# A change to a kernel

A Trainium2 kernel in Tile. Each change is traced through the code before it is run; then its result is given, and at the end why.

## The inputs

From the reference program:

~~~python
D_MODEL = 1024
BATCH = 1
SEQ = 512
DEPTH = 1
GDN_HEADS = 4
GDN_HEAD_DIM = 128
GDN_WIDTH = GDN_HEADS * GDN_HEAD_DIM
GDN_CONV = 4
GDN_CHUNK = 64
DIL_HEADS = 8
DIL_HEAD_DIM = 64
DIL_WIDTH = DIL_HEADS * DIL_HEAD_DIM
DIL_PATTERNS = ((128, 1), (512, 4), (2048, 16))
BAND_BLOCK = 128
MIX_WIDTH = GDN_WIDTH + DIL_WIDTH
IN_COLS = 3 * GDN_WIDTH + GDN_WIDTH + 2 * GDN_HEADS + 3 * DIL_WIDTH
D_FF = 2816
FFN_CONV = 3
EPS = 1e-6
DEPTH_2 = 2
GRID_W = 64
CTX_LEN = 256
EXPAND = 2
D_INNER = EXPAND * D_MODEL
HG_HEAD_DIM = 128
HG_HEADS = D_INNER // HG_HEAD_DIM
HG_STREAMS = 5
FT_GROUPS = 8
FT_GROUP_DIM = D_INNER // FT_GROUPS
CHUNK = 64
N_MIXERS = 2
N_HGRN = (DEPTH_2 + 1) // 2
N_FOURIER = DEPTH_2 // 2
_drawn_inputs = setup_inputs
def setup_inputs(seed=0):
    out = dict(first_inputs(seed))
    for name, value in second_inputs(seed + 1).items():
        if name != "x":
            out[name + "_2"] = value
    return out
def setup_inputs(seed=0):
    import zlib
    import numpy as np
    out = dict(_drawn_inputs(seed))
    spreads = {}
    factors = {'norm1_w': 3.5,
     'gdn_norm_w': 6.387,
     'norm2_w': 4.152,
     'final_norm_w': 2.822,
     'ctx_2': 8.0,
     'c_ctx_2': 8.0,
     'ada_b_2': 5.586,
     'norm_g_2': 3.419,
     'hg_lb_logits_2': 6.839,
     'hg_norm_g_2': 6.336}
    for name, (base, spread) in spreads.items():
        noise = np.random.default_rng([zlib.crc32(name.encode()), seed]).standard_normal(out[name].shape)
        drawn = base * np.exp(spread * noise) if base else spread * noise
        out[name] = __import__('jax').numpy.asarray(drawn.astype(out[name].dtype))
    for name, factor in factors.items():
        out[name] = (out[name] * factor).astype(out[name].dtype)
    return out
~~~

## The kernel

This version passes the check below. Parts that the changes do not touch are left out, as marked.

~~~python
from contextlib import ExitStack
import concourse.bass as bass
import concourse.tile as tile
from concourse import mybir
from concourse._compat import with_exitstack
F32 = mybir.dt.float32
F32R = mybir.dt.float32r
I32 = mybir.dt.int32
U32 = mybir.dt.uint32
AF = mybir.ActivationFunctionType
ALU = mybir.AluOpType
PSUM = bass.MemoryType.PSUM
P = 128
T = 512
TB = 4
D = 1024
KD = 8
TC = 256
EPS = 1e-6
FF_GROUPS = (5, 5, 4, 4, 4)
N_FF = 22
VEC = {}
# ... lines 23 to 30 left out
VEC_N = _off
CST_N = 576
OUT_SHAPE = (512, 1024)
def sub_ap(t, off, dims):
    return bass.AP(t.tensor, t.offset + off, [list(t.ap[0])] + [list(d) for d in dims])
@with_exitstack
def hybrid_kernel(ctx: ExitStack, tc: tile.TileContext, A: dict, out: bass.AP, dbg=None):
    nc = tc.nc
    act, dve, pool, pe = nc.scalar, nc.vector, nc.gpsimd, nc.tensor
    const = ctx.enter_context(tc.tile_pool(name="const", bufs=1))
    acts = ctx.enter_context(tc.tile_pool(name="acts", bufs=1))
    sm = ctx.enter_context(tc.tile_pool(name="sm", bufs=4))
    wk = ctx.enter_context(tc.tile_pool(name="wk", bufs=2))
    psp = ctx.enter_context(tc.tile_pool(name="psp", bufs=2, space=PSUM))
    pst = ctx.enter_context(tc.tile_pool(name="pst", bufs=2, space=PSUM))
    drp = ctx.enter_context(tc.tile_pool(name="drp", bufs=1, space=bass.MemoryType.DRAM))
    std = [drp.tile([P, 256], F32, name=f"std{h}") for h in range(16)]
    bg = ExitStack()
    adp = bg.enter_context(tc.tile_pool(name="adp", bufs=1, side="right"))
    def dump(name, ap):
        if dbg is not None and name in dbg:
            nc.sync.dma_start(dbg[name], ap)
    call = const.tile([P, CST_N + VEC_N + 512], F32, name="call")
# ... lines 54 to 57 left out
    def V(name, i=0, n=1):
        o, w = VEC[name]
        return vec[:, o + i:o + i + n]
    ident = cst[:, 0:128]
    ones = cst[:, 128:256]
    triu = cst[:, 256:384]
    def cmask(l):
        return cst[:, 384 + 32 * l:416 + 32 * l]
    def pt():
        return pst.tile([P, T], F32, name="pt", tag="pt")
    def v4(ap):
        return ap.rearrange("p (a b) -> p a b", a=TB)
    def b4(ap):
        return ap.unsqueeze(1).broadcast_to([P, TB, ap.shape[-1]])
    def col4(ap):
        return ap.unsqueeze(2).broadcast_to([P, ap.shape[-1], 128])
    def rsqrt(src, n, scale, eps, name):
        v = sm.tile([P, n], F32, name=name + "_v", tag=f"rs_v{n}")
        y = sm.tile([P, n], F32, name=name + "_y", tag=f"rs_y{n}")
        u = sm.tile([P, n], F32, name=name + "_u", tag=f"rs_u{n}")
        dve.tensor_scalar(v, src, float(scale), float(eps), ALU.mult, ALU.add)
        dve.tensor_scalar(y.bitcast(I32), v.bitcast(I32), 1, None, ALU.logical_shift_right)
        dve.tensor_scalar(y.bitcast(I32), y.bitcast(I32), -1, 0x5F3759DF, ALU.mult, ALU.add)
        for _ in range(3):
            dve.tensor_tensor(u, y, y, ALU.mult)
            dve.scalar_tensor_tensor(u, u, -0.5, v, ALU.mult, ALU.mult)
            dve.scalar_tensor_tensor(y, u, 1.5, y, ALU.add, ALU.mult)
        return y
    def bcast_rows(cols, ps=None):
        dg = wk.tile([P, TB, 128], F32, name="dg", tag="dg")
        dve.tensor_tensor(dg, b4(ident), col4(cols), ALU.mult)
        ps = pt() if ps is None else ps
        pe.matmul(ps, ones, dg.rearrange("p a b -> p (a b)"), start=True, stop=True)
        return ps
    def split(src, hi, lo, bias=None):
        if bias is None:
            act.activation(hi, src, AF.Copy)
            dve.tensor_tensor(lo, src, hi.bitcast(F32), ALU.subtract)
        else:
            act.activation(hi, src, AF.Identity, bias=bias)
            dve.scalar_tensor_tensor(lo, src, bias, hi.bitcast(F32), ALU.add, ALU.subtract)
    wst = {}
    def wload(src, n=1024, pre="w"):
        wp, nb = wst["pool"], wst["bufs"] if pre == "w" else 2
        w = []
        for i in range(0, n, 512):
            m = min(512, n - i)
            raw = wp.tile([P, m], F32, name="wraw", tag=pre + "raw", bufs=nb)
            nc.sync.dma_start(raw, src[:, i:i + m])
            hi = wp.tile([P, m], F32R, name="whi", tag=pre + "hi", bufs=nb)
            lo = wp.tile([P, m], F32R, name="wlo", tag=pre + "lo", bufs=nb)
            act.activation(hi, raw, AF.Copy)
            pool.tensor_tensor(lo, raw, hi.bitcast(F32), ALU.subtract)
            w.append((hi, lo))
        return w
    def wk_(w, k):
        s = slice((k % 4) * 128, (k % 4 + 1) * 128)
        return w[k // 4][0][:, s], w[k // 4][1][:, s]
    def mm3(ps, whi, wlo, hhi, hlo, first, last):
        pe.matmul(ps, whi, hhi, start=first, stop=False)
        pe.matmul(ps, whi, hlo, start=False, stop=False)
        pe.matmul(ps, wlo, hhi, start=False, stop=last)
    def proj(w, hhi, hlo, nk=KD, n=T, tag="pp"):
        ps = psp.tile([P, T], F32, name=tag, tag="pp")
        for k in range(nk):
            mm3(ps[:, 0:n], *wk_(w, k), hhi[k], hlo[k], k == 0, k == nk - 1)
        return ps
    def norm_cols(xs):
        acc = [wk.tile([P, T], F32, name=f"nacc{j}", tag="cv") for j in range(2)]
        for k in range(KD):
# ... lines 128 to 130 left out
            else:
                sq = wk.tile([P, T], F32, name="nsq", tag="nsq")
                act.activation(sq, xs[k], AF.Square)
                (dve if k % 2 else pool).tensor_tensor(a, a, sq, ALU.add)
        ps = pt()
# ... lines 136 to 139 left out
    def norm2_rows(xs, wcol):
        acc = wk.tile([P, T], F32, name="nacc", tag="cv")
        acw = wk.tile([P, T], F32, name="nacw", tag="cv")
        act.activation(acc, xs[0], AF.Square)
        act.activation(acw, xs[0], AF.Square, scale=wcol(0))
        for k in range(1, KD):
            sq = wk.tile([P, T], F32, name="nsq", tag="nsq")
            act.activation(sq, xs[k], AF.Square)
            dve.tensor_tensor(acc, acc, sq, ALU.add)
            sw = wk.tile([P, T], F32, name="nsw", tag="th")
            act.activation(sw, xs[k], AF.Square, scale=wcol(k))
            pool.tensor_tensor(acw, acw, sw, ALU.add)
        ps = pt()
        for j, a in enumerate((acc, acw)):
            for b in range(TB):
                pe.matmul(ps[:, j * TB + b:j * TB + b + 1], a[:, b * 128:(b + 1) * 128], ones[:, 0:1], start=True, stop=True)
        r1 = rsqrt(ps[:, 0:TB], TB, 1.0 / D, EPS, "n1")
        m2 = sm.tile([P, TB], F32, name="m2", tag="qsc")
# ... lines 158 to 163 left out
    def norm_split(xs, wcol, hhi, hlo, shcol=None):
        rb = bcast_rows(norm_cols(xs))
        for k in range(KD):
            h = wk.tile([P, T], F32, name="nh", tag="nsq")
            dve.scalar_tensor_tensor(h, xs[k], wcol(k), rb, ALU.mult, ALU.mult)
            split(h, hhi[k], hlo[k], None if shcol is None else shcol(k))
    def act_pair(nk=KD, n=T, nm="h"):
        return [[acts.tile([P, n], F32R, name=f"{nm}{c}{k}", tag=f"a{c}{k}", bufs=1) for k in range(nk)] for c in ("hi", "lo")]
    hvec = aux[:, 0:181]
    dve.tensor_scalar(hvec[:, 0:181], vec[:, VEC["conv"][0]:VEC["conv"][0] + 181], 0.5, None, ALU.mult)
    b1 = ExitStack()
    wst.update(pool=b1.enter_context(tc.tile_pool(name="wpa", bufs=2)), bufs=4)
    yp = b1.enter_context(tc.tile_pool(name="yp", bufs=1))
    ap_ = b1.enter_context(tc.tile_pool(name="ap", bufs=1))
    gp = b1.enter_context(tc.tile_pool(name="gp", bufs=1))
    x0 = [yp.tile([P, T], F32, name=f"x0_{k}", tag=f"y{k}") for k in range(KD)]
    bar = gp.tile([P, 64], F32, name="bar")
# ... lines 181 to 185 left out
    atab = ap_.tile([P, T], F32, name="atab")
    nc.sync.dma_start(atab, A["atab"])
    hhi, hlo = act_pair()
    for k in range(KD):
        act.activation(hhi[k], x0[k], AF.Copy, scale=V("norm1", k))
        dve.scalar_tensor_tensor(hlo[k], x0[k], V("norm1", k), hhi[k].bitcast(F32), ALU.mult, ALU.subtract)
    r1b = gp.tile([P, T], F32, name="r1b")
    act.activation(r1b, bcast_rows(norm_cols(x0)), AF.Copy)
    y32 = [yp.tile([P, T], F32, name=f"y{k}", tag=f"y{k}") for k in range(KD)]
    bahi = gp.tile([P, 64], F32R, name="bahi")
    balo = gp.tile([P, 64], F32R, name="balo")
# ... lines 197 to 200 left out
    ba = gp.tile([P, T], F32, name="ba", tag="kn", bufs=2)[0:8]
    dve.tensor_tensor(ba, pba[0:8], r1b[0:8], ALU.mult)
    pg = pt()
    for b in range(TB):
        pe.transpose(pg[:, b * 8:b * 8 + 8], ba[:, b * 128:(b + 1) * 128], ident[0:8, 0:8])
    gates = gp.tile([P, TB, 8], F32, name="gates")
    dve.tensor_copy(gates, pg[:, 0:32].rearrange("p (a b) -> p a b", a=TB))
    def gt(name):
        return gp.tile([P, TB, 4], F32, name=name)
    beta = gt("beta")
    act.activation(beta, gates[:, :, 0:4], AF.Tanh, scale=0.5)
    dve.tensor_scalar(beta, beta, 0.5, 0.5, ALU.mult, ALU.add)
    aa = gt("aa")
    dve.tensor_tensor(aa, gates[:, :, 4:8], V("dtb", 0, 4).unsqueeze(1).broadcast_to([P, TB, 4]), ALU.add)
    na = gt("na")
    dve.scalar_tensor_tensor(na, aa, -1.0, aa, ALU.mult, ALU.min)
    ey = gt("ey")
    act.activation(ey, na, AF.Exp)
    zz = gt("zz")
    dve.tensor_scalar(zz, ey, 2.0, None, ALU.add)
    dve.reciprocal(zz, zz)
    dve.tensor_tensor(zz, zz, ey, ALU.mult)
# ... lines 223 to 226 left out
    for m in (13, 11, 9, 7, 5, 3, 1):
        dve.tensor_tensor(sp, sp, z2, ALU.mult)
        dve.tensor_scalar(sp, sp, 1.0 / m, None, ALU.add)
    dve.scalar_tensor_tensor(sp, sp, 2.0, zz, ALU.mult, ALU.mult)
    dve.scalar_tensor_tensor(sp, aa, 0.0, sp, ALU.max, ALU.add)
    ea = gp.tile([P, 4], F32, name="ea")
    act.activation(ea, V("alog", 0, 4), AF.Exp)
    gg = gt("gg")
    dve.scalar_tensor_tensor(gg, sp, -1.0, ea.unsqueeze(1).broadcast_to([P, TB, 4]), ALU.mult, ALU.mult)
    pgc = pt()
    ggf = gg.rearrange("p a b -> p (a b)")
    pe.matmul(pgc[:, 0:16], triu, ggf, start=True, stop=True)
    pge = pt()
    pe.matmul(pge[:, 0:16], ones, ggf, start=True, stop=True)
    def v16(ap):
        return ap.rearrange("p (a b) -> p a b", a=TB)
    gc = gt("gc")
    dve.tensor_copy(gc, v16(pgc[:, 0:16]))
    gam = gt("gam")
    act.activation(gam, gc, AF.Exp)
    gend = gt("gend")
    act.activation(gend, v16(pge[:, 0:16]), AF.Exp)
    kec = gt("kec")
    dve.tensor_tensor(kec, v16(pge[:, 0:16]), gc, ALU.subtract)
    act.activation(kec, kec, AF.Exp)
    dve.tensor_tensor(kec, kec, beta, ALU.mult)
    dump("gc", gc)
    def conv_silu(ps, ci, dst):
        w = lambda i: hvec[:, ci * 4 + i:ci * 4 + i + 1]
        x = wk.tile([P, T], F32, name="cx", tag="nsq")
        dve.tensor_tensor(x, ps, r1b, ALU.mult)
        cv = wk.tile([P, T], F32, name="cv", tag="cv")
        act.activation(cv, x, AF.Copy, scale=w(3))
        for s in (1, 2, 3):
            dve.scalar_tensor_tensor(cv[:, s:], x[:, 0:T - s], w(3 - s), cv[:, s:], ALU.mult, ALU.add)
        th = wk.tile([P, T], F32, name="th", tag="th")
        act.activation(th, cv, AF.Tanh)
        dve.scalar_tensor_tensor(dst, th, 1.0, cv, ALU.add, ALU.mult)
    def silu2(ps, dst):
        th = wk.tile([P, T], F32, name="th", tag="th")
        act.activation(th, ps, AF.Tanh, scale=0.5)
        dve.scalar_tensor_tensor(dst, th, 1.0, ps, ALU.add, ALU.mult)
    def g512(name, tag, bufs=1):
        return gp.tile([P, T], F32, name=name, tag=tag, bufs=bufs)
    def pp():
        return psp.tile([P, T], F32, name="pp", tag="pp")
    def gdn_in(h):
# ... lines 274 to 277 left out
        tg = wk.tile([P, TB, 128], F32, name="tg", tag="dg")
        dve.tensor_tensor(tg, b4(triu), col4(gg[:, :, h]), ALU.mult)
        gr = pp()
        pe.matmul(gr, ones, tg.rearrange("p a b -> p (a b)"), start=True, stop=True)
        E = g512("E", "E")
        for b in range(TB):
            s = slice(b * 128, (b + 1) * 128)
            dve.tensor_scalar(E[:, s], gr[:, s], gc[:, b, h:h + 1], 0.0, ALU.subtract, ALU.min)
        act.activation(E, E, AF.Exp)
        qd = g512("qd", "qd", 2)
        act.activation(qd, gr, AF.Exp)
        for b in range(TB):
            s = slice(b * 128, (b + 1) * 128)
            dve.scalar_tensor_tensor(E[:, s], E[:, s], beta[:, b, h:h + 1], triu, ALU.mult, ALU.mult)
        pstat = pp()
        for j, s in enumerate((q, k)):
            sq = wk.tile([P, T], F32, name="nsq", tag="nsq")
            act.activation(sq, s, AF.Square)
            for b in range(TB):
                pe.matmul(pstat[:, j * 4 + b:j * 4 + b + 1], sq[:, b * 128:(b + 1) * 128], ones[:, 0:1], start=True, stop=True)
        rs = rsqrt(pstat[:, 0:8], 8, 1.0, EPS, "l2")
        qsc = sm.tile([P, TB], F32, name="qsc", tag="qsc")
        dve.tensor_scalar(qsc, rs[:, 0:4], 128.0 ** -0.5, None, ALU.mult)
        rkb = bcast_rows(rs[:, 4:8], pp())
        kn = g512("kn", "kn", 2)
        dve.tensor_tensor(kn, k, rkb, ALU.mult)
        pkk = pp()
        for b in range(TB):
            s = slice(b * 128, (b + 1) * 128)
            pe.matmul(pkk[:, s], kn[:, s], kn[:, s], start=True, stop=True)
        LT = g512("LT", "LT", 2)
        dve.tensor_tensor(LT, pkk, E, ALU.mult)
        pqk = pp()
        for b in range(TB):
            s = slice(b * 128, (b + 1) * 128)
            pe.matmul(pqk[:, s], kn[:, s], q[:, s], start=True, stop=True)
        at = g512("at", "at", 2)
        dve.tensor_tensor(at, pqk, E, ALU.mult)
# ... lines 316 to 322 left out
    def ptp(h):
        return pt() if h % 2 == 0 else ps1.tile([P, T], F32, name="pt1", tag="pt1")
    def gdn_rec(h, kn, v, qd, at, LT, zs, qsc):
        pkt = ptp(h)
        for b in range(TB):
            s = slice(b * 128, (b + 1) * 128)
            pe.transpose(pkt[:, s], kn[:, s], ident)
        kg = g512("kg", f"kg{h % 2}")
        ke = g512("ke", f"ke{h % 2}")
        for b in range(TB):
            s = slice(b * 128, (b + 1) * 128)
            act.activation(kg[:, s], pkt[:, s], AF.Copy, scale=gam[:, b, h:h + 1])
            act.activation(ke[:, s], pkt[:, s], AF.Copy, scale=kec[:, b, h:h + 1])
        pvt = ptp(h)
        for b in range(TB):
            s = slice(b * 128, (b + 1) * 128)
            pe.transpose(pvt[:, s], v[:, s], ident)
        vt = g512("vt", f"vt{h % 2}")
        act.activation(vt, pvt, AF.Copy)
        M = g512("M", f"M{h % 2}")
        pool.memset(M, 0.0)
        N = g512("N", f"N{h % 2}")
        Mc = gp.tile([P, 128], F32, name="Mc", tag=f"Mc{h % 2}")
        Lc = gp.tile([P, 128], F32, name="Lc", tag=f"Lc{h % 2}")
        lt = gp.tile([P, 4, 128], F32, name="lt", tag=f"lt{h % 2}")
        for r in range(0, 128, 32):
            act.activation(v4(Lc)[r:r + 32], v4(LT)[r:r + 32, :, r:r + 32], AF.Copy)
        l0 = gp.tile([P, 128], F32, name="l0", tag="l0")
# ... lines 351 to 353 left out
        pool.tensor_tensor(
            lt.rearrange("p l (a b) -> p l a b", a=TB),
            v4(Lc).unsqueeze(1).broadcast_to([P, 4, TB, 32]),
            cst[:, 416:544].rearrange("p (l b) -> p l b", l=4).unsqueeze(2).broadcast_to([P, 4, TB, 32]), ALU.mult)
        def small(ps, a, b_):
            for b in range(TB):
                for r in range(0, 128, 32):
                    q_, c = slice(r, r + 32), slice(b * 32, b * 32 + 32)
                    pe.matmul(ps[q_, c], a[q_, c], b_[q_, c], start=True, stop=True)
        for l in range(1, 5):
            pa = ptp(h)
            small(pa, lt[:, l - 1], N)
            a = g512("Aa", f"Aa{h % 2}")
            act.activation(a[:, 0:128], pa[:, 0:128], AF.Copy)
            pm = ptp(h)
            small(pm, a, Mc)
# ... lines 370 to 372 left out
        pool.memset(N6[0:32, :, 32:64], 0.0)
        pa = ptp(h)
        for b in range(TB):
            for r in (0, 64):
                c = slice(b * 32, b * 32 + 32)
                pe.matmul(pa[r + 32:r + 64, c], LT[r:r + 32, b * 128 + r + 32:b * 128 + r + 64], N[r:r + 32, c], start=True, stop=True)
        a = g512("Aa", f"Aa{h % 2}")
        act.activation(a[32:64, 0:128], pa[32:64, 0:128], AF.Copy)
        dve.tensor_copy(a[96:128, 0:128], pa[96:128, 0:128])
        pm = ptp(h)
        for b in range(TB):
            for r in (0, 64):
                q_, c = slice(r + 32, r + 64), slice(b * 32, b * 32 + 32)
                pe.matmul(pm[r:r + 32, c], a[q_, c], Mc[q_, c], start=True, stop=True)
            q_ = slice(32, 64)
            pe.matmul(pm[q_, c], Mc[q_, c], a[q_, c], start=True, stop=True)
        for r in (0, 32):
            act.activation(N6[r:r + 32, :, r:r + 32], v4(N[:, 0:128])[r:r + 32], AF.Copy)
        for r in range(0, 128, 32):
            pool.tensor_copy(v4(M)[r:r + 32, :, r:r + 32], v4(Mc)[r:r + 32])
        dve.tensor_scalar(N6[32:64, :, 0:32], v4(pm[:, 0:128])[32:64], -1.0, None, ALU.mult)
        for r in (0, 64):
            dve.tensor_scalar(v4(M)[r:r + 32, :, r + 32:r + 64], v4(pm[:, 0:128])[r:r + 32], -1.0, None, ALU.mult)
        pa = ptp(h)
        for b in range(TB):
            c = slice(b * 64, b * 64 + 64)
            pe.matmul(pa[64:128, c], LT[0:64, b * 128 + 64:b * 128 + 128], N[0:64, 128 + b * 64:192 + b * 64], start=True, stop=True)
        a = g512("Aa", f"Aa{h % 2}")
        act.activation(a[64:128, 0:256], pa[64:128, 0:256], AF.Copy)
        pm = ptp(h)
        for b in range(TB):
            c = slice(b * 64, b * 64 + 64)
            pe.matmul(pm[0:64, c], a[64:128, c], M[64:128, b * 128 + 64:b * 128 + 128], start=True, stop=True)
        dve.tensor_scalar(v4(M)[0:64, :, 64:128], pm[0:64, 0:256].rearrange("p (a b) -> p a b", a=TB), -1.0, None, ALU.mult)
        puv = ptp(h)
        for b in range(TB):
            s = slice(b * 128, (b + 1) * 128)
            pe.matmul(puv[:, s], M[:, s], vt[:, s], start=True, stop=True)
        uv = g512("uv", f"N{h % 2}")
        act.activation(uv, puv, AF.Copy)
        pwk = ptp(h)
        for b in range(TB):
            s = slice(b * 128, (b + 1) * 128)
            pe.matmul(pwk[:, s], kg[:, s], M[:, s], start=True, stop=True)
        wkT = g512("wkT", f"Aa{h % 2}")
        act.activation(wkT, pwk, AF.Copy)
        o = g512("o", f"kg{h % 2}")
        oss = sm.tile([P, TB], F32, name="oss", tag="oss")
        S = None
        for b in range(TB):
            s = slice(b * 128, (b + 1) * 128)
            if b:
                pw = ptp(h)
                pe.matmul(pw[:, 0:128], wkT[:, s], S, start=True, stop=True)
                dve.tensor_tensor(uv[:, s], uv[:, s], pw[:, 0:128], ALU.subtract)
            po = ptp(h)
            pe.matmul(po[:, 0:128], at[:, s], uv[:, s], start=True, stop=b == 0)
            if b:
                pe.matmul(po[:, 0:128], qd[:, s], S, start=False, stop=True)
            if b < TB - 1:
                pS = ptp(h)
                pe.matmul(pS[:, 0:128], ke[:, s], uv[:, s], start=True, stop=True)
                Sn = gp.tile([P, 128], F32, name="S", tag=f"S{h % 2}", bufs=3)
                if b == 0:
                    dve.tensor_copy(Sn, pS[:, 0:128])
                else:
                    dve.scalar_tensor_tensor(Sn, S, gend[:, b, h:h + 1], pS[:, 0:128], ALU.mult, ALU.add)
                S = Sn
            act.activation(o[:, s], po[:, 0:128], AF.Copy, scale=qsc[:, b:b + 1])
            osq = wk.tile([P, 128], F32, name="osq", tag="osq", bufs=1)
            dve.tensor_tensor_reduce(osq, o[:, s], o[:, s], 1.0, 0.0, ALU.mult, ALU.add, oss[:, b:b + 1])
        ro = rsqrt(oss, TB, 1.0 / 128, EPS, "or")
        pot = ptp(h)
        for b in range(TB):
            s = slice(b * 128, (b + 1) * 128)
            act.activation(o[:, s], o[:, s], AF.Copy, scale=ro[:, b:b + 1])
            pe.transpose(pot[:, s], o[:, s], ident)
        dve.scalar_tensor_tensor(y32[h], pot, hvec[:, 180:181], zs, ALU.mult, ALU.mult)
    ps1 = b1.enter_context(tc.tile_pool(name="ps1", bufs=2, space=PSUM))
    psa = b1.enter_context(tc.tile_pool(name="psa", bufs=2, space=PSUM))
    def pa():
        return psa.tile([P, T], F32, name="pa", tag="pa")
    def attn_score(q, k, i, e):
        r = slice(64 * e, 64 * e + 64)
        n = 128 * (i + 1)
        c0 = 384 - 128 * i
        ps = pa()
        pe.matmul(ps[:, 0:n], q[r, i * 128:n], k[r, 0:n], start=True, stop=True)
        pr = ap_.tile([P, T], F32, name="pr", tag="pr", bufs=2)
        mx = sm.tile([P, 1], F32, name="mx", tag="mx")
        dve.tensor_tensor_reduce(pr[:, 0:n], ps[:, 0:n], atab[:, c0:512], -0.125, 3.0e38, ALU.add, ALU.min, mx)
        den = sm.tile([P, 1], F32, name="den", tag="den")
        act.activation(pr[:, 0:n], pr[:, 0:n], AF.Exp, scale=-1.0, bias=mx, accum_out=den)
        dve.reciprocal(den, den)
        dg = ap_.tile([P, 128], F32, name="adg", tag="adg", bufs=2)
        dve.tensor_scalar(dg, ident, den, None, ALU.mult)
        return pr, dg
    def attn_trans(pr, dg, i):
        n = 128 * (i + 1)
        pT = pa()
        for j in range(i + 1):
            pe.matmul(pT[:, j * 128:(j + 1) * 128], pr[:, j * 128:(j + 1) * 128], dg, start=True, stop=True)
        PT = ap_.tile([P, T], F32, name="PT", tag="PT", bufs=2)
        act.activation(PT[:, 0:n], pT[:, 0:n], AF.Copy)
        return PT
    def attn_pv(p, vt, PT, i, e):
        r = slice(64 * e, 64 * e + 64)
        po = pa()
        for j in range(i + 1):
            pe.matmul(po[r, 0:128], vt[:, j * 128 + 64 * e:j * 128 + 64 * e + 64], PT[:, j * 128:(j + 1) * 128], start=j == 0, stop=j == i)
        act.activation(y32[4 + p][r, i * 128:(i + 1) * 128], po[r, 0:128], AF.Copy)
    def attn_pair(p):
        q = ap_.tile([P, T], F32, name="aq", tag="aq")
        k = ap_.tile([P, T], F32, name="ak", tag="ak")
        v = ap_.tile([P, T], F32, name="av", tag="pr", bufs=2)
        for d, ci in ((q, 16 + p), (k, 20 + p), (v, 24 + p)):
            ps = pa()
            pmm(wload(A["w_in"][ci], pre="a"), hhi, hlo, ps)
            dve.tensor_tensor(d, ps, r1b, ALU.mult)
        pv = pa()
        for b in range(TB):
            s = slice(b * 128, (b + 1) * 128)
            pe.transpose(pv[:, s], v[:, s], ident)
        vt = ap_.tile([P, T], F32, name="avt", tag="avt")
        act.activation(vt, pv, AF.Copy)
        units = [(i, e) for i in range(TB) for e in range(2)]
        sc, tr = {}, {}
        for u in range(len(units) + 2):
            if u < len(units):
                sc[u] = attn_score(q, k, *units[u])
            if 1 <= u <= len(units):
                tr[u - 1] = attn_trans(*sc[u - 1], units[u - 1][0])
            if u >= 2:
                attn_pv(p, vt, tr[u - 2], *units[u - 2])
    mod = aux[:, 184:280].rearrange("p (a b) -> p a b", b=2)
    gsc = aux[:, 280:304].rearrange("p (a b) -> p a b", b=8)
    lbt = aux[:, 304:496].rearrange("p (a b) -> p a b", b=32)
    def bpt():
        return cps.tile([P, T], F32, name="cpt", tag="cpt")
    def lbc(j, d, h):
        return lbt[:, j, d * 16 + h:d * 16 + h + 1]
    def silu_ev(ps, dst):
        th = wk.tile([P, T], F32, name="th", tag="th")
        act.activation(th, ps, AF.Tanh, scale=0.5)
        act.activation(dst, ps, AF.Copy)
        dve.scalar_tensor_tensor(dst, th, 1.0, dst, ALU.add, ALU.mult)
    def gate_f(ps, th, d, h, f, k):
        act.activation(th, ps, AF.Tanh, scale=0.5)
        act.activation(f, th, AF.Identity, scale=lbc(4, d, h), bias=lbc(3, d, h))
        act.activation(k, th, AF.Identity, scale=lbc(5, d, h), bias=lbc(4, d, h))
    def adaln_init():
        sc = adp.tile([P, 8, 32], F32, name="sc")
        th = adp.tile([P, 16], F32, name="adth")
        act.activation(th, V("c", 0, 16), AF.Tanh, scale=0.5)
        dve.scalar_tensor_tensor(th, th, 1.0, V("c", 0, 16), ALU.add, ALU.mult)
        dve.memset(sc, 0.0)
        for m in range(2):
            dve.tensor_scalar(sc[:, :, m], th[:, m * 8:m * 8 + 8], 0.5, None, ALU.mult)
        l0, l1 = V("lbl", 0, 32), V("lbl", 32, 32)
        dve.tensor_tensor(lbt[:, 0], l0, l1, ALU.max)
        dve.tensor_tensor(lbt[:, 1], l0, lbt[:, 0], ALU.subtract)
        dve.tensor_tensor(lbt[:, 2], l1, lbt[:, 0], ALU.subtract)
        act.activation(lbt[:, 1:3], lbt[:, 1:3], AF.Exp)
        dve.tensor_tensor(lbt[:, 2], lbt[:, 1], lbt[:, 2], ALU.add)
        dve.reciprocal(lbt[:, 2], lbt[:, 2])
# ... lines 538 to 540 left out
        dve.tensor_scalar(lbt[:, 5], lbt[:, 0], 0.5, -0.5, ALU.mult, ALU.add)
        return sc
    def adaln_round(sc, r, psum):
        ps = psum()
        for k in range(KD):
            for i in range(2):
                w = adp.tile([P, T], F32, name="araw", tag="araw", bufs=3)
                nc.sync.dma_start(w, A["ada_w"][r, k][:, i * T:(i + 1) * T])
                for j in range(2):
                    g = 2 * i + j
                    pe.matmul(ps[32 * g:32 * g + 32, 0:256], sc[:, k], w[:, j * 256:(j + 1) * 256], start=k == 0, stop=k == KD - 1)
        row = adp.tile([P, 256], F32, name="adrow", tag="adrow")
        act.activation(row, ps[:, 0:256], AF.Copy)
        ptr = psum()
        for j in range(2):
            pe.transpose(ptr[:, j * 128:(j + 1) * 128], row[:, j * 128:(j + 1) * 128], ident)
        for m in range(2):
            dve.tensor_tensor(
# ... lines 559 to 561 left out
    def adaln_vec():
        sc = adq.tile([P, D], F32, name="scb")
        nc.sync.dma_start(sc, A["cvec"].broadcast_to([P, D]))
        for i in range(0, D, T):
            th = wk.tile([P, T], F32, name="th", tag="th")
            s = sc[:, i:i + T]
            act.activation(th, s, AF.Tanh, scale=0.5)
            dve.scalar_tensor_tensor(s, th, 1.0, s, ALU.add, ALU.mult)
        return sc
    def adaln_cols(sc, cols):
        for c in cols:
            acc = aux[:, 498 + c % 4:499 + c % 4]
            for i in range(2):
                w = adp.tile([P, T], F32, name="araw", tag="araw", bufs=3)
                nc.sync.dma_start(w, A["ada_v"][c - 16][:, i * T:(i + 1) * T])
                dve.tensor_tensor_reduce(w, w, sc[:, i * T:(i + 1) * T], 0.5, acc if i else V("adab", c), ALU.mult, ALU.add, mod[:, c, 0:1] if i else acc)
    def make_gsc(j, ng, ci, m):
        dve.scalar_tensor_tensor(gsc[:, j], mod[:, ci:ci + 8, m], 1.0, V(ng, 0, 8), ALU.add, ALU.mult)
    def cwload(src):
        w = []
        for j in range(2):
            raw = cfp.tile([P, T], F32, name="craw", tag="craw", bufs=3)
            nc.sync.dma_start(raw, src[:, j * T:(j + 1) * T])
            hi = cfp.tile([P, T], F32R, name="chi_", tag="cwhi", bufs=3)
            lo = cfp.tile([P, T], F32R, name="clo_", tag="cwlo", bufs=3)
            act.activation(hi, raw, AF.Copy)
            pool.tensor_tensor(lo, raw, hi.bitcast(F32), ALU.subtract)
            w.append((hi, lo))
        return w
    def pmm(w, hi, lo, ps):
        for k in range(KD):
            mm3(ps, *wk_(w, k), hi[k], lo[k], k == 0, k == KD - 1)
    def ctx_norm():
        chi, clo = [[cfp.tile([P, TC], F32R, name=f"c{c}{k}") for k in range(KD)] for c in ("hi", "lo")]
        acc = cfp.tile([P, TC], F32, name="cacc", tag="cth")
        def cload(k):
            x = cfp.tile([P, 2, TC], F32, name="cx", tag="cX", bufs=2)[:, 0]
            nc.sync.dma_start(x, A["ctx"][k])
            return x
        act.activation(acc, cload(0), AF.Square)
        for k in range(1, KD):
            sq = cfp.tile([P, TC], F32, name="csq", tag="csq")
            act.activation(sq, cload(k), AF.Square)
            dve.tensor_tensor(acc, acc, sq, ALU.add)
        ps = bpt()
        for b in range(2):
            pe.matmul(ps[:, b:b + 1], acc[:, b * 128:(b + 1) * 128], ones[:, 0:1], start=True, stop=True)
        rs = rsqrt(ps[:, 0:2], 2, 1.0 / D, EPS, "cn")
        dg = cfp.tile([P, 2, 128], F32, name="cdg", tag="csq")
        dve.tensor_tensor(dg, ident.unsqueeze(1).broadcast_to([P, 2, 128]), col4(rs), ALU.mult)
        rb = bpt()
        pe.matmul(rb[:, 0:TC], ones, dg.rearrange("p a b -> p (a b)"), start=True, stop=True)
        for k in range(KD):
            h = cfp.tile([P, TC], F32, name="cnh", tag="csq")
# ... lines 616 to 618 left out
    def ctx_head(h, chi, clo):
        X = cfp.tile([P, 2, TC], F32, name="cX", tag="cX", bufs=2)
        F = cfp.tile([P, 2, TC], F32, name="cF", tag="cF", bufs=2)
        ps = cps.tile([P, T], F32, name="cpp", tag="cpp")
        for d in range(2):
            pd = ps[:, d * TC:(d + 1) * TC]
            pmm(cwload(A["hg_w"][16 * (1 + d) + h]), chi, clo, pd)
            gate_f(pd, cfp.tile([P, TC], F32, name="cth", tag="cth"), d, h, F[:, d], X[:, d])
        psv = cps.tile([P, T], F32, name="cpp", tag="cpp")
        pmm(cwload(A["hg_w"][48 + h]), chi, clo, psv[:, 0:TC])
        v = cfp.tile([P, TC], F32, name="cv", tag="cv")
        act.activation(v, psv[:, 0:TC], AF.Copy)
        cur, L = F, TC
        for l in range(8):
# ... lines 633 to 637 left out
            if l < 7:
                nx = cfp.tile([P, 2, L // 2], F32, name="cT", tag=f"cT{l}")
# ... lines 640 to 643 left out
        for b in range(2):
            pe.transpose(pvx[:, b * 128:(b + 1) * 128], v[:, b * 128:(b + 1) * 128], ident)
        vT = cfp.tile([P, TC], F32, name="cvT", tag="cvT")
        act.activation(vT, pvx[:, 0:TC], AF.Copy)
        pk = bpt()
        for b in range(2):
            for d in range(2):
                pe.transpose(pk[:, (2 * d + b) * 128:(2 * d + b + 1) * 128], X[:, d, b * 128:(b + 1) * 128], ident)
        kT = cfp.tile([P, T], F32, name="ckT", tag="ckT")
        act.activation(kT, pk, AF.Copy)
# ... lines 654 to 657 left out
        so = cfp.tile([P, 256], F32, name="so", tag="cv")
# ... lines 659 to 673 left out
    for k in range(KD):
        dump(f"y{k}", y32[k])
    yhi, ylo = act_pair()
    for k in range(KD):
        split(y32[k], yhi[k], ylo[k])
    b1.close()
    wst.update(pool=ctx.enter_context(tc.tile_pool(name="wpb", bufs=2)), bufs=5)
    xp = ctx.enter_context(tc.tile_pool(name="xp", bufs=1, reuse_waits="tile"))
    xs = [xp.tile([P, T], F32, name=f"x{k}", tag=f"x{k}") for k in range(KD)]
    for k in range(KD):
        nc.sync.dma_start(xs[k], A["x"][k])
    cfp = bg.enter_context(tc.tile_pool(name="cfp", bufs=1, side="right"))
    cps = bg.enter_context(tc.tile_pool(name="cps", bufs=2, space=PSUM, side="right"))
    chi, clo = ctx_norm()
    adq = bg.enter_context(tc.tile_pool(name="adq", bufs=1, side="right"))
    scb = adaln_vec()
    for c in range(KD):
        ps = proj(wload(A["w_out"][c]), yhi, ylo)
# ... lines 692 to 696 left out
    with tc.tile_pool(name="fp", bufs=2, reuse_waits="tile") as fp:
        def fconv(ps, ci, half):
            cv = wk.tile([P, T], F32, name="cv", tag="cv")
            w = (lambda i: hvec[:, 48 + ci * 3 + i:49 + ci * 3 + i]) if half else (lambda i: V("fconv", ci * 3 + i))
            act.activation(cv, ps, AF.Copy, scale=w(2))
            for s in (1, 2):
                dve.scalar_tensor_tensor(cv[:, s:], ps[:, 0:T - s], w(2 - s), cv[:, s:], ALU.mult, ALU.add)
            return cv
        f0 = 0
        for gi, gn in enumerate(FF_GROUPS):
            uhi, ulo = [[fp.tile([P, T], F32R, name=f"u{c}{j}", tag=f"u{c}{j}") for j in range(gn)] for c in ("hi", "lo")]
            for j in range(gn):
                f = f0 + j
                g = fconv(proj(wload(A["w_up"][f]), hhi, hlo), f, True)
                th = wk.tile([P, T], F32, name="th", tag="th")
                act.activation(th, g, AF.Tanh)
# ... lines 713 to 721 left out
            if gi < 4:
                adaln_cols(scb, range(16 + 8 * gi, 24 + 8 * gi))
            for h in range(3 * gi, min(3 * gi + (4 if gi == 4 else 3), 16)):
                ctx_head(h, chi, clo)
    make_gsc(2, "ng1", 32, 0)
# ... lines 727 to 731 left out
    for k in range(KD):
        h = wk.tile([P, T], F32, name="nh", tag="nsq")
        dve.scalar_tensor_tensor(h, xs[k], fg0[:, k:k + 1], rb2, ALU.mult, ALU.mult)
        split(h, hhi[k], hlo[k], mod[:, k, 0:1])
    r1s = wk.tile([P, T], F32, name="r1s", tag="cv")
# ... lines 737 to 740 left out
    hgw4 = aux[:, 496:497]
    dve.tensor_scalar(hgw4, V("hgw"), 0.25, None, ALU.mult)
    b2 = ExitStack()
    psx = ctx.enter_context(tc.tile_pool(name="psx", bufs=2, space=PSUM, reuse_waits="tile"))
    psy = ctx.enter_context(tc.tile_pool(name="psy", bufs=1, space=PSUM, side="right", reuse_waits="tile"))
    def px():
        return psx.tile([P, T], F32, name="px", tag="px")
    def py():
        return psy.tile([P, T], F32, name="py", tag="py")
    def pz():
        return psy.tile([P, T], F32, name="pz", tag="pz")
    hp = b2.enter_context(tc.tile_pool(name="hp", bufs=2, reuse_waits="tile"))
    def hgrn_a(h):
        X = hp.tile([P, 4, T], F32, name="X", tag="X", bufs=3)
        F = hp.tile([P, 2, T], F32, name="F", tag="F")
        q = hp.tile([P, T], F32, name="hq", tag="hq")
        st = hp.tile([P, 2, 128], F32, name="st", tag="st", bufs=3)
        nc.sync.dma_start(st.rearrange("p a b -> p (a b)"), std[h])
        silu_ev(proj(wload(A["hg_w"][h]), hhi, hlo), q)
        for d in range(2):
            ps = proj(wload(A["hg_w"][16 * (1 + d) + h]), hhi, hlo)
            gate_f(ps, wk.tile([P, T], F32, name="th", tag="th"), d, h, F[:, d], X[:, 3 * d])
        kd = hp.tile([P, T], F32, name="kd", tag="kd")
# ... lines 764 to 767 left out
    def hgrn_vz(h):
        v = hp.tile([P, T], F32, name="hv", tag="hv")
        act.activation(v, proj(wload(A["hg_w"][48 + h]), hhi, hlo), AF.Copy)
        zs = hp.tile([P, T], F32, name="hz", tag="hz")
        silu_ev(proj(wload(A["hg_w"][64 + h]), hhi, hlo), zs)
        pv = pz()
        for b in range(TB):
            pe.transpose(pv[:, b * 128:(b + 1) * 128], v[:, b * 128:(b + 1) * 128], ident)
        vt = hp.tile([P, T], F32, name="hvt", tag="hvt")
        act.activation(vt, pv, AF.Copy)
        return vt, zs
    def hgrn_b(X, F, q, kd):
        S = hp.tile([P, T], F32, name="S", tag="S")
        Sc = hp.tile([P, 128], F32, name="Sc", tag="Sc", bufs=1)
        def blocks(ps, a, b_, w, x):
            for b in range(TB):
                for r in range(0, 128, w):
                    i, j = b * 128 + r, b * 128 + (r ^ x)
                    pe.matmul(ps[r:r + w, b * w:(b + 1) * w], a[:, i:i + w], b_[:, j:j + w], start=True, stop=True)
        def place(src, w, x):
            for r in range(0, 128, w):
                c = r ^ x
                act.activation(v4(S)[r:r + w, :, c:c + w], src[r:r + w, 0:TB * w].rearrange("p (a b) -> p a b", a=TB), AF.Copy)
# ... lines 791 to 794 left out
        for l in range(7):
            m = 1 << l
            ps = px()
            kc = hp.tile([P, T], F32, name="kc", tag="kc")
            act.activation(kc.rearrange("p (n a m) -> p n a m", a=2, m=m), sub_ap(X, 0, [[2 * m, T // (2 * m)], [3 * T + m, 2], [1, m]]), AF.Copy)
            qc = hp.tile([P, T], F32, name="qc", tag="qc")
# ... lines 801 to 818 left out
            nx = hp.tile([P, 2, L // 2], F32, name="hT", tag=f"hT{l}", bufs=1)
# ... lines 820 to 823 left out
    def hgrn_c(h, X, st, S, cur, vt, zs):
        yh = hp.tile([P, T], F32R, name="hyh", tag="hyh", bufs=6)
        yl = hp.tile([P, T], F32R, name="hyl", tag="hyl", bufs=6)
        kT = []
        for d in range(2):
            pk = pt()
            for b in range(d, d + TB - 1):
                s = slice(b * 128, (b + 1) * 128)
                pe.transpose(pk[:, s], X[:, 3 * d, s], ident)
            t_ = hp.tile([P, T], F32, name="hkT", tag="hkT")
            s = slice(d * 128, (d + TB - 1) * 128)
            act.activation(t_[:, s], pk[:, s], AF.Copy)
            kT.append(t_)
        states = {}
        for d in range(2):
            order = list(range(TB)) if d == 0 else list(range(TB - 1, -1, -1))
            pS = pt()
            for b in order[:-1]:
                s = slice(b * 128, (b + 1) * 128)
                pe.matmul(pS[:, s], kT[d][:, s], vt[:, s], start=True, stop=True)
            cs = st[:, d]
            for j, b in enumerate(order):
                states[d, b] = cs
                if j < TB - 1:
                    ns = hp.tile([P, 128], F32, name="hS", tag="hS", bufs=6)
                    dve.scalar_tensor_tensor(ns, cs, cur[:, d, b:b + 1], pS[:, b * 128:(b + 1) * 128], ALU.mult, ALU.add)
                    cs = ns
        po = py()
        sq = wk.tile([P, T], F32, name="nsq", tag="nsq")
        oss = sm.tile([P, TB], F32, name="oss", tag="oss")
        for b in range(TB):
            s = slice(b * 128, (b + 1) * 128)
            pe.matmul(po[:, s], S[:, s], vt[:, s], start=True, stop=False)
            pe.matmul(po[:, s], X[:, 2, s], states[0, b], start=False, stop=False)
            pe.matmul(po[:, s], X[:, 1, s], states[1, b], start=False, stop=True)
            act.activation(sq[:, s], po[:, s], AF.Square, accum_out=oss[:, b:b + 1])
        rs = rsqrt(oss, TB, 1.0 / 512.0, EPS, "hr")
        dve.tensor_tensor(v4(sq), v4(po), col4(rs), ALU.mult)
        pot = pt()
        for b in range(TB):
# ... lines 864 to 869 left out
    def hgrn_out(h0, n):
        for c in range(KD):
            w = wload(A["hg_wo"][c][:, h0 * 128:(h0 + n) * 128], n * 128)
            ps = psp.tile([P, T], F32, name="pd", tag="pp")
            for i in range(n):
                mm3(ps, *wk_(w, i), *ys[h0 + i], i == 0, i == n - 1)
            dve.scalar_tensor_tensor(xs[c], ps, mod[:, 16 + c, 0:1], xs[c], ALU.mult, ALU.add)
# ... lines 877 to 891 left out
    with tc.tile_pool(name="tp", bufs=2) as tp, tc.tile_pool(name="tcp", bufs=1) as tcp:
        fd = [tcp.tile([P, 2, 3, 128], F32R, name=f"fd{i}") for i in range(2)]
        cs = [[tcp.tile([P, T], F32R, name=f"cs{i}{b}") for b in range(TB)] for i in range(2)]
        fhi, flo = [[tcp.tile([P, T], F32R, name=f"f{c}{k}") for k in range(KD)] for c in ("hi", "lo")]
        def load_split(hi, lo, src):
            n = src.shape[-1]
            raw = tp.tile([P, T], F32, name="dftraw", tag="fy", bufs=4)[:, 0:n]
            nc.sync.dma_start(raw, src)
            split(raw, hi, lo)
# ... lines 901 to 904 left out
        def tok_major(k, col, half, dst):
            xw = wk.tile([P, T], F32, name="xw", tag="th")
            act.activation(xw, xs[k], AF.Copy, scale=col)
            for b in range(TB):
                pe.transpose(half[b][:, (k % 4) * 128:(k % 4 + 1) * 128], xw[:, b * 128:(b + 1) * 128], ident)
                if k % 4 == 3:
                    if b % 2:
                        dve.tensor_copy(dst[b], half[b])
                    else:
                        act.activation(dst[b], half[b], AF.Copy)
        def halves():
            return [py(), pz(), px(), px()]
        def xt_tiles():
            return [[tp.tile([P, T], F32, name=f"xt{b}", tag=t, bufs=4) for b in range(TB)] for t in ("fy", "fz")]
# ... lines 919 to 925 left out
        shs = sm.tile([P, KD], F32, name="shs", tag="rs_v8")
        dve.tensor_scalar(shs, mod[:, 24:32, 0], 2.0 ** 0.5, None, ALU.mult)
        hT = []
        for f in range(2):
            for b in range(TB):
                i = f * TB + b
                th_ = tp.tile([P, T], F32R, name="hTh", tag="uh" if i < 3 else "tyh", bufs=3 if i < 3 else 5)
                tl_ = tp.tile([P, T], F32R, name="hTl", tag="ul" if i < 3 else "tyl", bufs=3 if i < 3 else 5)
# ... lines 934 to 944 left out
        for k in range(KD):
            h = wk.tile([P, T], F32, name="nh", tag="nsq")
            dve.scalar_tensor_tensor(h, xs[k], gsc[:, 2, k:k + 1], rb, ALU.mult, ALU.mult)
            split(h, hhi[k], hlo[k], mod[:, 24 + k, 0:1])
        def ft_z(g):
            zs = []
            for j in range(2):
                z = tp.tile([P, T], F32, name="fz", tag="fz", bufs=4)
                silu2(proj(wload(A["ft_w"][16 + 2 * g + j]), hhi, hlo), z)
                zs.append(z)
            return zs
        def ft_u(g):
            us = []
            for j in range(2):
                ps = proj(wload(A["ft_w"][2 * g + j]), fhi, flo)
                uh = tp.tile([P, T], F32R, name="uh", tag="uh", bufs=3)
                ul = tp.tile([P, T], F32R, name="ul", tag="ul", bufs=3)
# ... lines 962 to 969 left out
            for ps, fwd, rev in ((pA, ALU.subtract, ALU.add), (pB, ALU.add, ALU.subtract)):
                y = tp.tile([P, T], F32, name="fy", tag="fy", bufs=4)
# ... lines 972 to 976 left out
        def ft_y(g, ys, zs):
            r = []
            for j in range(2):
                y = ys[j]
                dump(f"fy{2 * g + j}", y)
                dve.scalar_tensor_tensor(y, zs[j], 0.5, y, ALU.mult, ALU.mult)
                yh = tp.tile([P, T], F32R, name="tyh", tag="tyh", bufs=5)
                yl = tp.tile([P, T], F32R, name="tyl", tag="tyl", bufs=5)
                split(y, yh, yl)
                r.append((yh, yl))
            return r
        def ft_out(t0, yl_):
            n = len(yl_)
            for c in range(KD):
                w = wload(A["ft_wo"][c][:, t0 * 128:(t0 + n) * 128], n * 128)
                ps = psp.tile([P, T], F32, name="pd", tag="pp")
                for i in range(n):
                    mm3(ps, *wk_(w, i), *yl_[i], i == 0, i == n - 1)
                dve.scalar_tensor_tensor(xs[c], ps, mod[:, 40 + c, 0:1], xs[c], ALU.mult, ALU.add)
# ... lines 996 to 1020 left out
def _layout(inputs):
    import numpy as np
    def g(n):
        return np.asarray(inputs[n])
    def ctile(w):
        k, c = w.shape
        return np.ascontiguousarray(w.reshape(k // 128, 128, c // 128, 128).transpose(2, 1, 0, 3).reshape(c // 128, 128, k))
    def cols(v):
        return v.reshape(-1, 128).T
    A = {}
# ... lines 1031 to 1071 left out
    mult = ((dl >= 0) & (dl <= 128)).astype(np.float32)
# ... lines 1073 to 1088 left out
def kernel(**inputs):
# ... lines 1090 to 1095 left out
    A = {n: nc.dram_tensor("in_" + n, a.shape, mybir.dt.from_np(a.dtype), kind="ExternalInput").ap() for n, a in arrays.items()}
    out = nc.dram_tensor("out_0", OUT_SHAPE, F32, kind="ExternalOutput").ap()
# ... lines 1098 to 1103 left out
~~~

## The check

Each version is built for the chip and then run in the instruction-level simulator with its race detector on. The run must end, and the outputs must be finite and agree with the reference within bounds. A version can fail by a data race, a semaphore race, a deadlock, NaN or inf, wrong values, a read of memory that it has not written, or a refusal by the build. The simulator fills memory that was never written with NaN and refuses most reads of bytes that still belong to an earlier tile. Tile gives a tile its slot at its first write; tiles of one tag take their slots in the order in which the code first writes them, while other ready work may be reordered; a deadlock over slots is found when the kernel is built.

## Change 1, to the kernel above

~~~diff
--- before.py
+++ after.py
@@ -452,39 +452,48 @@
     psa = b1.enter_context(tc.tile_pool(name="psa", bufs=2, space=PSUM))
     def pa():
         return psa.tile([P, T], F32, name="pa", tag="pa")
-    def attn_score(q, k, i, e):
-        r = slice(64 * e, 64 * e + 64)
+    def attn_score(q, k, i):
         n = 128 * (i + 1)
         c0 = 384 - 128 * i
-        ps = pa()
-        pe.matmul(ps[:, 0:n], q[r, i * 128:n], k[r, 0:n], start=True, stop=True)
-        pr = ap_.tile([P, T], F32, name="pr", tag="pr", bufs=2)
-        mx = sm.tile([P, 1], F32, name="mx", tag="mx")
-        dve.tensor_tensor_reduce(pr[:, 0:n], ps[:, 0:n], atab[:, c0:512], -0.125, 3.0e38, ALU.add, ALU.min, mx)
-        den = sm.tile([P, 1], F32, name="den", tag="den")
-        act.activation(pr[:, 0:n], pr[:, 0:n], AF.Exp, scale=-1.0, bias=mx, accum_out=den)
+        ps = [pa() for e in range(2)]
+        for e in range(2):
+            r = slice(64 * e, 64 * e + 64)
+            pe.matmul(ps[e][:, 0:n], q[r, i * 128:n], k[r, 0:n], start=True, stop=True)
+        den = sm.tile([P, 2], F32, name="den", tag="den")
+        pr = []
+        for e in range(2):
+            w = ap_.tile([P, T], F32, name="pr", tag="pr", bufs=4)
+            mx = sm.tile([P, 1], F32, name="mx", tag="mx")
+            dve.tensor_tensor_reduce(w[:, 0:n], ps[e][:, 0:n], atab[:, c0:512], -0.125, 3.0e38, ALU.add, ALU.min, mx)
+            act.activation(w[:, 0:n], w[:, 0:n], AF.Exp, scale=-1.0, bias=mx, accum_out=den[:, e:e + 1])
+            pr.append(w)
         dve.reciprocal(den, den)
-        dg = ap_.tile([P, 128], F32, name="adg", tag="adg", bufs=2)
-        dve.tensor_scalar(dg, ident, den, None, ALU.mult)
-        return pr, dg
-    def attn_trans(pr, dg, i):
+        return pr, den
+    def attn_trans(pr, i):
         n = 128 * (i + 1)
-        pT = pa()
-        for j in range(i + 1):
-            pe.matmul(pT[:, j * 128:(j + 1) * 128], pr[:, j * 128:(j + 1) * 128], dg, start=True, stop=True)
-        PT = ap_.tile([P, T], F32, name="PT", tag="PT", bufs=2)
-        act.activation(PT[:, 0:n], pT[:, 0:n], AF.Copy)
+        PT = []
+        for e in range(2):
+            pT = pa()
+            for j in range(i + 1):
+                s = slice(j * 128, (j + 1) * 128)
+                pe.transpose(pT[:, s], pr[e][:, s], ident)
+            w = ap_.tile([P, T], F32, name="PT", tag="PT", bufs=2)
+            act.activation(w[:, 0:n], pT[:, 0:n], AF.Copy)
+            PT.append(w)
         return PT
-    def attn_pv(p, vt, PT, i, e):
-        r = slice(64 * e, 64 * e + 64)
+    def attn_pv(vt, PT, den, i, ot):
         po = pa()
-        for j in range(i + 1):
-            pe.matmul(po[r, 0:128], vt[:, j * 128 + 64 * e:j * 128 + 64 * e + 64], PT[:, j * 128:(j + 1) * 128], start=j == 0, stop=j == i)
-        act.activation(y32[4 + p][r, i * 128:(i + 1) * 128], po[r, 0:128], AF.Copy)
+        for e in range(2):
+            for j in range(i + 1):
+                pe.matmul(po[:, 64 * e:64 * e + 64], PT[e][:, j * 128:(j + 1) * 128], vt[:, j * 128 + 64 * e:j * 128 + 64 * e + 64], start=j == 0, stop=j == i)
+        dve.tensor_tensor(
+            ot[:, i * 128:(i + 1) * 128].rearrange("p (a b) -> p a b", a=2),
+            po[:, 0:128].rearrange("p (a b) -> p a b", a=2),
+            den.unsqueeze(2).broadcast_to([P, 2, 64]), ALU.mult)
     def attn_pair(p):
-        q = ap_.tile([P, T], F32, name="aq", tag="aq")
+        q = ap_.tile([P, T], F32, name="aq", tag="aq", bufs=2)
         k = ap_.tile([P, T], F32, name="ak", tag="ak")
-        v = ap_.tile([P, T], F32, name="av", tag="pr", bufs=2)
+        v = ap_.tile([P, T], F32, name="av", tag="pr", bufs=4)
         for d, ci in ((q, 16 + p), (k, 20 + p), (v, 24 + p)):
             ps = pa()
             pmm(wload(A["w_in"][ci], pre="a"), hhi, hlo, ps)
@@ -495,15 +504,20 @@
             pe.transpose(pv[:, s], v[:, s], ident)
         vt = ap_.tile([P, T], F32, name="avt", tag="avt")
         act.activation(vt, pv, AF.Copy)
-        units = [(i, e) for i in range(TB) for e in range(2)]
+        ot = ap_.tile([P, T], F32, name="aot", tag="aq", bufs=2)
         sc, tr = {}, {}
-        for u in range(len(units) + 2):
-            if u < len(units):
-                sc[u] = attn_score(q, k, *units[u])
-            if 1 <= u <= len(units):
-                tr[u - 1] = attn_trans(*sc[u - 1], units[u - 1][0])
-            if u >= 2:
-                attn_pv(p, vt, tr[u - 2], *units[u - 2])
+        for i in range(TB + 2):
+            if i < TB:
+                sc[i] = attn_score(q, k, i)
+            if 1 <= i <= TB:
+                tr[i - 1] = attn_trans(sc[i - 1][0], i - 1)
+            if i >= 2:
+                attn_pv(vt, tr[i - 2], sc[i - 2][1], i - 2, ot)
+        po = pa()
+        for b in range(TB):
+            s = slice(b * 128, (b + 1) * 128)
+            pe.transpose(po[:, s], ot[:, s], ident)
+        act.activation(y32[4 + p], po, AF.Copy)
     mod = aux[:, 184:280].rearrange("p (a b) -> p a b", b=2)
     gsc = aux[:, 280:304].rearrange("p (a b) -> p a b", b=8)
     lbt = aux[:, 304:496].rearrange("p (a b) -> p a b", b=32)
~~~

### Trace

1. The diff, hunk by hunk.
- `attn_score`: both heads per call. Two `pa` PSUM tiles, `den` becomes [P, 2], tag `pr` goes from 2 to 4 buffers, tag `adg` is removed.
- `attn_trans`: `pe.transpose` with `ident` replaces the matmul with `dg`. Two `pT` and two `PT` tiles per call, tag `PT` stays at `bufs=2`.
- `attn_pv`: operands swapped, output `po[:, 64e:64e+64]` for both heads in one bank, a VectorE multiply by `den` into the new tile `ot`.
- `attn_pair`: tag `aq` goes from 1 to 2 buffers and is shared with `ot`. `v` follows tag `pr` at 4.
- The loop runs 6 trips over `i`, followed by four transposes of `ot` and one copy into `y32[4 + p]`.

2. Code order of the new loop, with S, T and V for score, trans and pv:
i=0: S0. i=1: S1, T0. i=2: S2, T1, V0. i=3: S3, T2, V1. i=4: T3, V2. i=5: V3.
The skew is the old one, but each stage now makes two tiles per tag where it made one.

3. Tag `PT`, 2 slots. The writes are `act.activation(w[:, 0:n], pT[:, 0:n], AF.Copy)`. The only readers are the matmuls of `attn_pv`.
- T0 writes PT(0,0) and PT(0,1), which fills both slots.
- T1 writes PT(1,0), which needs a slot, and a slot is freed only once V0 has read PT(0,0).
- V0 stands after T1 in the code.
In the passing version T(u-1) came before V(u-2) with one tile each, so two were live. Now four are live in code order. Other ready work may be reordered, so can V0 run ahead of the copy into PT(1,0)? That depends on V0 getting its `po`.

4. Tag `pa`, pool `psa` with `bufs=2`. Tiles of this tag in order of first write, after the three projections and `pv`:
ps(0,0), ps(0,1), ps(1,0), ps(1,1), pT(0,0), pT(0,1), ps(2,0), ps(2,1), pT(1,0), pT(1,1), po(0), ps(3,0) and so on.
Each is released by its reader:
- ps(i,e) by the `tensor_tensor_reduce` that writes a `pr` tile;
- pT(i,e) by the copy into `PT`;
- po(i) by the multiply into `ot`.

5. Running that list with two slots.
- ps(0,0) and ps(0,1) take both banks and are freed by their reduces, given `pr` slots (step 7). The same holds for ps(1,0) and ps(1,1).
- pT(0,0) and pT(0,1) are written, copied into the two free `PT` slots and freed.
- ps(2,0) and ps(2,1) pass through and are freed.
- pT(1,0) takes one bank and pT(1,1) the other. Their readers are the copies into PT(1,0) and PT(1,1), and both `PT` slots still hold PT(0,0) and PT(0,1).
- po(0) is first written by `pe.matmul(po[:, 64 * e:64 * e + 64], PT[e][...], vt[...], start=j == 0, ...)`. Tiles of one tag are first written in code order, so po(0) comes after pT(1,0) and pT(1,1), and it needs one of their banks.

6. The cycle, written out.
- po(0) needs a `pa` slot, held by pT(1,0) and pT(1,1).
- pT(1,0) is released by its copy into PT(1,0), and pT(1,1) by its copy into PT(1,1).
- Those copies need a `PT` slot, held by PT(0,0) and PT(0,1).
- PT(0,0) and PT(0,1) are released only by V0's matmuls, which write po(0).
Is there another way out? `po` comes from `pa()`, the same tag, and no printed line gives `pa` a third buffer. No other instruction reads PT(0,e). In the passing version pT(u-1) always found a free `PT` slot, so its bank could be freed without waiting for `po`. Here the ring closes at trip i=2 of the first `attn_pair` call on every schedule. The call site of `attn_pair` is left out; the cycle lies wholly inside the printed function.

7. Tag `pr`, 4 slots: does it block earlier? `v` takes slot 1 and is freed by the four transposes into `pv`. S0 takes two slots and S1 two more, the fourth being the one `v` released. S2 needs two slots, freed by T0's transposes, which precede S2 in the code. Trip 3 has the same form: S3 follows T1, whose transposes read pr(1,e) into the two banks. The peak is four, so this tag adds no cycle.

8. Tag `den` in `sm`, `bufs=4`. den(i) lives from S(i) to V(i). At trip 3 S3 writes den(3) while den(1) and den(2) are live, three of four slots. Both columns are written by `accum_out=den[:, e:e + 1]` before `dve.reciprocal(den, den)`. `mx` is read by the next activation and freed at once.

9. Tag `aq`, 2 slots: `q` and `ot` of one pair. `q` is last read in S3, `ot` is first written in V0, so both are live and both fit. The next pair's `q` takes the slot of the old `q`. All four 128-column blocks of `ot` are written, for i=0 to 3, before the final transposes read them.

10. SBUF growth in pool `ap`, per partition: `pr` adds 2 × 2048 bytes, `aq` adds 2048, `adg` removes 2 × 512. The net is 5120 bytes. The total cannot be formed, since allocations in `gdn_in` and elsewhere are left out. PSUM is unchanged: `psp`, `pst`, `ps1` and `psa` at two banks each.

11. Row tiles. `ps[0]` uses operand rows 0 to 63 and `ps[1]` rows 64 to 127, issued back to back. The Trainium skill, "PSUM — Partial Sum Buffer", warns that different row tiles may not write one bank at the same time. Each has its own `pa()` tile, and while both are live the banks differ.

12. Two groups in `po`. Head 0 runs j=0 to i in columns 0 to 63 and ends before head 1 starts in columns 64 to 127. The same page states that a starting matmul clears the bank's written bits but not its data, and that matmuls complete in program order. Head 0 receives no later accumulation, so its sums survive.

13. Values. `PT[e]` block j is [key, query] and serves as the stationary operand; `vt` is [key, dim]. The output is [query, dim], so `den` per query partition is the right scale. For i=3, n=512 and c0=0, as before. The final transpose gives [dim, token] with head e on rows 64e, the old layout of `y32[4 + p]`. The multiply takes one PSUM input and one SBUF input, which VectorE allows, and writes fp32 to SBUF.

14. Weighing. The arithmetic, the banks and the tags `pr`, `den` and `aq` close. A refusal for space is possible from 5120 extra bytes but cannot be shown. The slot cycle between `pa` and `PT` in step 6 is certain on the printed lines and ranks first. The forecast is a deadlock over slots, found when the kernel is built.

Verdict before the run: it deadlocks (chance of passing: 7 in 100).

### Result

The version deadlocked.

~~~text
DeadlockException: Deadlock detected!
Tile araw_5114 (needed by I-5115, InstDMACopy from kernel.py::590) is waiting for a slot of tag 'araw' (without tag= or offset=, a tile's tag is its name) of pool 'adp' (bufs=3); all of that tag's slots are held by araw_5105, araw_5108, araw_5111.
Tile hhi0_3816 (needed by I-3832, InstActivation from kernel.py::94) is waiting for a slot of tag 'ahi0' of pool 'acts' (bufs=1); all of that tag's slots are held by hhi0_142.
Tile whi_3083 (needed by I-3085, InstActivation from kernel.py::109) is waiting for a slot of tag 'ahi' of pool 'wpa' (bufs=2); all of that tag's slots are held by whi_3045, whi_3051.
Tile wraw_3119 (needed by I-3120, InstDMACopy from kernel.py::106) is waiting for a slot of tag 'araw' of pool 'wpa' (bufs=2); all of that tag's slots are held by wraw_3081, wraw_3087.
Tile hhi1_3817 (needed by I-3834, InstActivation from kernel.py::94) is waiting for a slot of tag 'ahi1' of pool 'acts' (bufs=1); all of that tag's slots are held by hhi1_143.
Tile pa_2965 (needed by I-2966, InstMatmult from kernel.py::488) is waiting for a slot of tag 'pa' (without tag= or offset=, a tile's tag is its name) of pool 'psa' (bufs=2); all of that tag's slots are held by pa_2955, pa_2960.
Tile PT_2958 (needed by I-2959, InstActivation from kernel.py::481) is waiting for a slot of tag 'PT' (without tag= or offset=, a tile's tag is its name) of pool 'ap' (bufs=2); all of that tag's slots are held by PT_2935, PT_2939.
Tile hhi2_3818 (needed by I-3836, InstActivation from kernel.py::94) is waiting for a slot of tag 'ahi2' of pool 'acts' (bufs=1); all of that tag's slots are held by hhi2_144.
Tile hhi3_3819 (needed by I-3838, InstActivation from kernel.py::94) is waiting for a slot of tag 'ahi3' of pool 'acts' (bufs=1); all of that tag's slots are held by hhi3_145.
If the tiles on a line above must be live at the same time, raise bufs= for their tag or give some of them another tag.
[cut]
~~~

## Trying a fix

Step 6 found it: pa_2965 is po(0), waiting on pT tiles pa_2955 and pa_2960; PT_2958, needed by I-2959, waits on PT_2935 and PT_2939, which only V0 releases. The repair must put V0 before T1; reordering needs no extra SBUF.

~~~diff
--- before.py
+++ after.py
@@ -510,8 +510,8 @@
             if i < TB:
                 sc[i] = attn_score(q, k, i)
+            if i >= 2:
+                attn_pv(vt, tr[i - 2], sc[i - 2][1], i - 2, ot)
             if 1 <= i <= TB:
                 tr[i - 1] = attn_trans(sc[i - 1][0], i - 1)
-            if i >= 2:
-                attn_pv(vt, tr[i - 2], sc[i - 2][1], i - 2, ot)
         po = pa()
         for b in range(TB):
~~~

Trip 2 becomes S2, V0, T1. The ps(2,e) banks are freed by reduces into slots that T0 released, so po(0) gets a bank, V0 reads both PT tiles, and T1 finds two free slots. S3 follows T1, so four pr slots suffice. At most three den tiles are live. The order adds no buffer; the unproved risk is the change's own 5120 bytes per partition, which a space check may have yet to judge. Chance of passing: 83 in 100.

The patched version passed the check.

The run confirms that the new order removes the slot cycle and that the change's 5120 extra bytes per partition fit when the kernel is built; the patched version was not run on a chip. The patch cures the fault and keeps the skew and all buffer counts. It gives up tracing T1 ahead of V0. "The repair must put V0 before T1" is too strong: `bufs=4` for `PT` would break the cycle too, untested.

## Why change 1 failed

The check's rule decides the case: a tile gets its slot at its first write, and tiles of one tag are first written in code order, so `po` could not pass the two `pT` tiles in tag `pa`. The original kernel had the same call order, but `attn_trans` made one `PT` tile per call, so its copy found a free slot and could release its bank without waiting for `po`.

On a chip. The build stops while the instructions are being ordered, so no program exists and nothing reaches a chip.

The trace in hindsight. Steps 4 to 6 decided it, and they hold. Step 2 overstated one point: `attn_pv` still makes one `po` per call and `attn_score` one `den`, so not every stage makes two tiles per tag. Step 10 left the space total open because of left-out lines; the patched version keeps the same `bufs` and the same 5120 extra bytes, so space was no fault. Steps 7 to 9 and 11 to 13 concern tags, banks and arithmetic that the patched version keeps, and the check accepted them.

To carry over. When a stage of a hand-pipelined loop starts making two tiles per call, recount for each tag how many tiles are live in code order against its `bufs`. Check also whether the reader that frees a slot of a full tag needs a slot of another tag whose holders are released only by an instruction that itself waits for a slot of the full tag.
